# A change to a kernel

A Trainium2 kernel in Tile. Each change is traced through the code before it is run; then its result is given, and at the end why.

## The inputs

From the reference program:

~~~python
D_MODEL = 1024
BATCH = 1
SEQ = 512
DEPTH = 2
POOL_WINDOWS = (2, 4, 8, 16)
POOL_GROUPS = len(POOL_WINDOWS)
POOL_GROUP_DIM = D_MODEL // 8
POOL_DIM = POOL_GROUPS * POOL_GROUP_DIM
POOL_WMAX = max(POOL_WINDOWS)
HEAD_DIM = 64
N_Q_HEADS = D_MODEL // 128
N_KV_HEADS = 2
GQA_GROUP = N_Q_HEADS // N_KV_HEADS
ATTN_DIM = N_Q_HEADS * HEAD_DIM
KV_DIM = N_KV_HEADS * HEAD_DIM
WINDOW = 128
BLOCK = 128
ROPE_THETA = 500000.0
ROT_DIM = HEAD_DIM // 4
N_BRANCHES = 2
IN_DIM = POOL_DIM + ATTN_DIM + 2 * KV_DIM + N_BRANCHES * D_MODEL
D_FF = 2816
EPS = 1e-6
kernel_name = "hybrid_pool_swa_macaron"
_drawn_inputs = setup_inputs
def setup_inputs(seed: int = 0) -> dict:
    key = jax.random.key(seed)
    ks = jax.random.split(key, 17)
    f32 = jnp.float32
    def w(k, shape, fan_in):
        return jax.random.normal(k, shape, f32) * (fan_in ** -0.5)
    def gain(k, shape):
        return 1.0 + 0.05 * jax.random.normal(k, shape, f32)
    L = DEPTH
    return {
        "x": jax.random.normal(ks[0], (BATCH, SEQ, D_MODEL), f32),
        "ln_ffn1": gain(ks[1], (L, D_MODEL)),
        "w_ffn1_gu": w(ks[2], (L, D_MODEL, 2 * D_FF), D_MODEL),
        "w_ffn1_down": w(ks[3], (L, D_FF, D_MODEL), D_FF),
        "ln_mix": gain(ks[4], (L, D_MODEL)),
        "w_in": w(ks[5], (L, D_MODEL, IN_DIM), D_MODEL),
        "pool_w": w(ks[6], (L, POOL_GROUPS, POOL_GROUP_DIM, POOL_GROUP_DIM), POOL_GROUP_DIM),
        "pool_scale": 1.0 + 0.1 * jax.random.normal(ks[7], (L, POOL_DIM), f32),
        "w_pool_branch": w(ks[8], (L, POOL_DIM, D_MODEL), POOL_DIM),
        "q_norm": gain(ks[9], (L, HEAD_DIM)),
        "k_norm": gain(ks[10], (L, HEAD_DIM)),
        "sinks": 0.5 * jax.random.normal(ks[11], (L, N_Q_HEADS), f32),
        "w_attn_branch": w(ks[12], (L, ATTN_DIM, D_MODEL), ATTN_DIM),
        "w_out": w(ks[13], (L, D_MODEL, D_MODEL), D_MODEL),
        "ln_ffn2": gain(ks[14], (L, D_MODEL)),
        "w_ffn2_gu": w(ks[15], (L, D_MODEL, 2 * D_FF), D_MODEL),
        "w_ffn2_down": w(ks[16], (L, D_FF, D_MODEL), D_FF),
    }
def setup_inputs(seed=0):
    import zlib
    import numpy as np
    out = dict(_drawn_inputs(seed))
    spreads = {}
    factors = {'q_norm': 8.0, 'k_norm': 8.0, 'sinks': 49.945}
    for name, (base, spread) in spreads.items():
        noise = np.random.default_rng([zlib.crc32(name.encode()), seed]).standard_normal(out[name].shape)
        drawn = base * np.exp(spread * noise) if base else spread * noise
        out[name] = __import__('jax').numpy.asarray(drawn.astype(out[name].dtype))
    for name, factor in factors.items():
        out[name] = (out[name] * factor).astype(out[name].dtype)
    return out
~~~

## The kernel

This version passes the check below. Parts that the changes do not touch are left out, as marked.

~~~python
import math
from contextlib import ExitStack
import numpy as np
import concourse.bass as bass
import concourse.tile as tile
from concourse import mybir
from concourse._compat import with_exitstack
F32 = mybir.dt.float32
F32R = mybir.dt.float32r
BF16 = mybir.dt.bfloat16
I32 = mybir.dt.int32
AF = mybir.ActivationFunctionType
# ... lines 13 to 15 left out
P = 128
L = 2
S = 512
# ... lines 19 to 21 left out
HT = S // 2
ORDER = ("a11", "s1", "s2", "a12", "s3", "s4", "a22")
B11, T1, T2, T3, T4, B21, B22 = range(7)
TS = T2, T3, T4
AT = {"a11": 0, "s1": 1, "s2": 2, "a12": 0, "s3": 1, "s4": 2, "a22": 0}
OF = {"a11": B11, "s1": T1, "s2": T2, "a12": B21, "s3": T3, "s4": B22, "a22": T4}
NB = S // P
HQ = 8
HKV = 2
G = 4
HD = 64
ROT = 16
EPS = 1e-6
WIN = (2, 4, 8, 16)
CH = 1024
NEG = -1e30
TB = 6
RAW = 7
HI, LO = 4, 3
# ... lines 41 to 47 stand in the diff
    l_s3=30, h_s4=30, a22=31, l_s4=31, h_a22=32, l_a22=32,
)
C_ID = 0
C_LQ = C_ID + P
C_LT = C_LQ + P
C_COS = C_LT + P
C_SIN = C_COS + NB * ROT
C_WC = C_SIN + NB * ROT
C_N = C_WC + 4 * 16
def _consts():
    c = np.zeros((P, C_N), np.float32)
    i = np.arange(P)
    c[:, C_ID:C_ID + P] = np.eye(P)
# ... lines 61 to 69 left out
    for g, w in enumerate(WIN):
# ... lines 71 to 82 left out
class Parts:
    def __init__(self, parts):
        self.parts = parts
    def tile(self, *args, **kw):
        self.parts.append(self.parts.pop(0))
        return self.parts[-1]
# ... lines 89 to 95 left out
def trunk(ctx, tc, x0, xT, consts, vecs, rows, w_g4, w_g3, w_d8, w_d6, w_kv, w_uq, w_pool, w_gate, w_br, w_out, out):
# ... lines 97 to 99 left out
    cp, rw, xp = pool("cp", 1, side="right"), pool("rw", RAW, side="right"), pool("xp", 1, side="right")
    tp, sp = pool("tp", TB, side="right"), pool("sp", 2, side="right")
# ... lines 102 to 118 left out
    def temp(name, dt=F32):
        return tp.tile([P, S], dt, name=name, tag="t")
    def halves(t):
        return t.rearrange("p (i t) -> p i t", t=HT)
    unsettled, slow = [], []
    def settle():
        while unsettled:
            unsettled.pop(0)()
            tick()
    def tick(n=1):
        for _ in range(min(n, len(slow))):
            slow.pop(0)()
    def halve(hi, lo, src):
        nc.scalar.copy(out=hi, in_=src)
        unsettled.append(lambda: nc.vector.tensor_tensor(out=lo, in0=src, in1=hi.bitcast(F32), op=ALU.subtract))
    def split(hi, lo, src, scale=None):
        if scale is None:
            nc.scalar.copy(out=hi, in_=src)
            nc.vector.tensor_tensor(out=lo, in0=src, in1=hi.bitcast(F32), op=ALU.subtract)
# ... lines 138 to 142 left out
    class Weights:
        def __init__(self):
# ... lines 145 to 147 left out
            for l in range(L):
                for f in range(2):
# ... lines 150 to 160 left out
                    for gi, (at, group) in enumerate(groups(plain)):
# ... lines 162 to 173 left out
                        else:
                            w = w_d6[l, f]
                            cols = slice(0, CH), slice(CH, 3 * S)
                            self.block(lambda h, k, c, w=w: w[h, k][:, cols[c]], (CH, S), ORDER)
        def add(self, kind, n, src=None, more=None, of=None):
# ... lines 179 to 183 left out
        def block(self, w, sizes, order, start=False, between=(), moved=False):
            name, first = {}, len(self.loads)
# ... lines 186 to 206 left out
            c["raw"] = rw.tile([P, CH], F32, name="raw")
# ... lines 208 to 229 left out
                        c["raw"] = self.sums.tile([P, CH], F32, name="sums")
# ... lines 231 to 240 left out
        def high(self, upto):
            while len(self.hi) < min(upto, self.summed):
                c = self.plan[len(self.hi)]
                self.hi.append(wh_.tile([P, CH], F32R, name="wh"))
                nc.scalar.copy(out=self.hi[-1][:, :c["n"]], in_=c["raw"][:, :c["n"]])
                c["uses"] -= 1
        def low(self, upto):
            while len(self.lo) < min(upto, len(self.hi)):
                i = len(self.lo)
                c, n = self.plan[i], self.plan[i]["n"]
                self.lo.append(wl_.tile([P, CH], F32R, name="wl"))
# ... lines 252 to 260 left out
        def parts_of_first(self, k):
            c = self.plan[0]
            if k == 0:
                self.hi.append(wh_.tile([P, CH], F32R, name="wh"))
                self.lo.append(wl_.tile([P, CH], F32R, name="wl"))
            cols = slice(k * c["n"] // 2, (k + 1) * c["n"] // 2)
# ... lines 267 to 283 left out
        nc.tensor.matmul(pt, wh, ah, start=i == 0, stop=False)
        nc.tensor.matmul(pt, wh, al, start=False, stop=False)
        nc.tensor.matmul(pt, wl, ah, start=False, stop=i == n - 1)
    def gemm(pt, terms, hooks={}):
# ... lines 288 to 291 left out
    def pairs(w, acts, base=0):
        cols = [slice((base + k) * P, (base + k + 1) * P) for k in range(len(acts))]
        return [(w[0][:, c], w[1][:, c], *a) for c, a in zip(cols, acts)]
    def rsqrt_steps(y, v):
        t = sp.tile(list(v.shape), F32, name="rs_t%d" % math.prod(v.shape[1:]))
        steps = [
# ... lines 298 to 311 left out
    class Norm:
# ... lines 313 to 318 left out
        def opened(self):
            if self.one is None:
                self.one = {i: [xl.tile([P, 4, HT], F32R, name="xg", tag=f"{t}{side}") for side in range(2)]
                            for i, t in ((B11, "b11"), (T1, "t1"))}
                self.two = [xl.tile([P, 2, 4, HT], F32R, name="xg2", tag=f"b2{side}") for side in range(2)]
                self.more, self.keep = {}, {}
# ... lines 325 to 339 left out
        def feed(self, q, i, pt):
            self.opened()
            for k in range(2):
                for b in range(2):
                    at = k * HT + b * P
# ... lines 345 to 347 left out
            def scaled(xg):
                for k in range(2):
                    cols, n = slice(k * HT, (k + 1) * HT), 2 * q + k
# ... lines 351 to 367 left out
        def t3(self, j):
            self.keep[4, j] = t = self.place(1, 2, j, F32)
            nc.vector.tensor_tensor(out=t, in0=self.keep[2, j], in1=self.keep[1, j], op=ALU.subtract)
        def t2(self, j):
            t = self.keep[0, j]
            nc.vector.scalar_tensor_tensor(
                out=t, in0=t, scalar=-1.0, in1=self.keep[4, j], op0=ALU.mult, op1=ALU.subtract
# ... lines 375 to 378 left out
        def t4(self, j):
            u = temp("t4")
            nc.vector.scalar_tensor_tensor(
                out=u, in0=self.keep[0, j], scalar=-1.0, in1=self.keep[3, j], op0=ALU.mult, op1=ALU.subtract
            )
            halve(*self.both(T4, j), u)
        def first(self, j, src, scale):
            d = temp("d")[:, :HT]
            nc.vector.tensor_tensor(out=d, in0=src[:, :HT], in1=src[:, HT:], op=ALU.subtract)
            split(*self.of(T1, j), d, scale=scale)
        def others(self, j, src, xg, scale):
            t, u = temp("t23"), temp("t4")[:, :HT]
            nc.vector.scalar_tensor_tensor(
                out=t[:, HT:], in0=src[:, HT:], scalar=scale, in1=xg[:, HT:], op0=ALU.mult, op1=ALU.add
            )
            tick()
            nc.vector.scalar_tensor_tensor(
                out=t[:, :HT], in0=src[:, :HT], scalar=scale, in1=t[:, HT:], op0=ALU.mult, op1=ALU.subtract
            )
            tick()
            nc.vector.scalar_tensor_tensor(
                out=u, in0=t[:, :HT], scalar=-1.0, in1=xg[:, :HT], op0=ALU.mult, op1=ALU.subtract
            )
            tick()
            split(*self.of(T2, j), t[:, :HT])
            split(*self.of(T3, j), t[:, HT:])
            split(*self.of(T4, j), u)
        def split_plain(self, k, b12, src):
            g = self.gain[:, k:k + 1]
            self.opened()
            if k < 4:
                split(*self.of(B11, k), src[:, :HT], scale=g)
                split(*(t[:, k, :] for t in b12), src[:, HT:], scale=g)
            else:
                split(*(t[:, :, k - 4, :] for t in self.two), halves(src), scale=g)
        def square(self, k, src, acc):
            if k == 0:
                nc.scalar.activation(out=acc, in_=src, func=AF.Square)
            else:
                sq = temp("sq")
                nc.scalar.activation(out=sq, in_=src, func=AF.Square)
                nc.vector.tensor_tensor(out=acc, in0=acc, in1=sq, op=ALU.add)
        def squares(self, d, b):
            nc.scalar.activation(
                out=temp("sq"), in_=x[:, b, d * S:(d + 1) * S], func=AF.Square, accum_out=self.part[:, d, b:b + 1]
            )
        def sums(self, acc=None, pt=None):
            v = sp.tile([P, NB], F32, name="rs_v")
            if acc is not None:
# ... lines 428 to 432 left out
            nc.vector.tensor_scalar(
                out=v, in0=pt[:, :NB], scalar1=1.0 / D, scalar2=EPS, op0=ALU.mult, op1=ALU.add
# ... lines 435 to 438 left out
            slow.append(lambda: nc.vector.tensor_scalar(
                out=self.nrstd, in0=self.rstd, scalar1=-1.0, scalar2=None, op0=ALU.mult
# ... lines 441 to 443 left out
    def due(bank=None):
        if pend:
            pend.pop(0)(bank)
    def left(nm):
        last = [(lambda bank, q=q: nm.feed(q, 0, bank)) for q in (2, 3)]
        step = lambda f: [(lambda bank, j=j: f(j)) for j in range(2)]
        if nm.mixer:
            pend.extend([lambda bank, j=j: [nm.b12(j), nm.t3(j)] for j in range(2)] + last + step(nm.t1) + step(nm.t2))
        else:
            pend.extend(step(nm.t3) + step(nm.t2) + last)
        pend.extend(step(nm.t3_split) + step(nm.t4))
    def feeds(nm, *banks):
        feed = lambda q, t, at: lambda: nm.feed(q, t, banks[at][:, 0, :])
        mid = {
            ("s3", 0, 1): feed(0, 0, 0), ("s3", 1, 1): feed(1, 0, 1), ("s4", 1, 0): feed(2, 1, 0),
            ("s4", 1, 1): feed(3, 1, 1), ("a22", 0, 1): feed(0, 1, 0), ("a22", 1, 0): feed(1, 1, 1),
        }
# ... lines 461 to 467 stand in the diff
            pt, first = bank[kind], kind in ("a11", "s1", "a12") or kind == "s4" and C is Dd
            k0 = 0
# ... lines 470 to 480 stand in the diff
                            mid[kind, c, q, k]()
                    if (kind, c, q) in mid:
                        settle()
                        mid[kind, c, q]()
                k0 += kn
                if c < len(sizes) - 1:
                    W.prep()
            after = steps[kind](pt[:, :, :n])
            settle()
            W.prep()
            if after:
                after()
        roles.reverse()
        if len(roles) > 2:
            order_.reverse()
# ... lines 496 to 502 left out
    class Down:
        def __init__(self, turn, op_of, f_of, aside_of, coef, nxt, last=False):
            f, ops, turns = {}, {}, []
            def high(name, src, n):
                ops[name] = op_of(name)
                hi, lo = (ops[name][:, i, :, :n] for i in range(2))
                nc.scalar.copy(out=hi, in_=src)
                ops[name, "low"] = lambda: nc.vector.tensor_tensor(
                    out=lo, in0=src, in1=hi.bitcast(F32), op=ALU.subtract
                )
            def low(name):
                ops.pop((name, "low"))()
            def turned(src, i, t, n):
# ... lines 516 to 520 left out
                if i == 0 and t == 1:
                    f["b"] = f_of("b")[:, :, :n]
                    nc.scalar.copy(out=f["b"], in_=pt)
                elif i == 0:
                    high("a11", pt, n)
                    f["a"] = f_of("a")[:, :, :n]
                    nc.vector.tensor_tensor(out=f["a"], in0=pt, in1=f["b"], op=ALU.subtract)
                    high("s1", f["a"], n)
                elif t == 1:
                    f["c"] = f_of("c")[:, :, :n]
                    nc.scalar.copy(out=f["c"], in_=pt)
                    nc.vector.scalar_tensor_tensor(
                        out=f["a"], in0=f["a"], scalar=-1.0, in1=f["c"], op0=ALU.mult, op1=ALU.subtract
                    )
                    high("s2", f["a"], n)
                else:
                    high("a12", pt, n)
                    ops["t4"] = lambda: nc.vector.scalar_tensor_tensor(
                        out=f["a"], in0=f["a"], scalar=-1.0, in1=pt, op0=ALU.mult, op1=ALU.subtract
                    )
            def flush():
                if turns:
                    turned(*turns.pop(0))
            def down(n, final, roles, more={}):
                jn = n // P
                def add(t, d, c):
                    def go(pt):
                        y = x[:, 2 * t:2 * t + 2, d * S:(d + 1) * S]
                        nc.vector.scalar_tensor_tensor(out=y, in0=pt, scalar=c, in1=y, op0=ALU.mult, op1=ALU.add)
                    return go
                def whole(t, d, qs=range(2)):
                    if not final:
                        return
                    for q in qs:
                        b = 2 * t + q
                        if last:
                            nc.sync.dma_start(
                                out=out[b * P:(b + 1) * P, d * S:(d + 1) * S], in_=x[:, b, d * S:(d + 1) * S]
                            )
                        else:
                            nxt.squares(d, b)
                def aside():
                    t, d, c, pt, half = pend_x[0]
                    nc.scalar.activation(out=half, in_=pt, func=AF.Copy, scale=c)
                def gathered():
                    t, d, _, _, half = pend_x.pop(0)
                    nc.gpsimd.dma_start(out=x[:, 2 * t:2 * t + 2, d * S:(d + 1) * S], in_=half, accum_op=ALU.add)
                pend_x = []
                def a11(pt):
                    pend_x.append((0, 0, coef, pt, aside_of(0)))
                    return flush
                def s1(pt):
                    pend_x.append((1, 1, -coef, pt, aside_of(1)))
                    nc.vector.tensor_tensor(out=f["b"], in0=f["c"], in1=f["b"], op=ALU.subtract)
                def s2(pt):
                    add(1, 0, coef)(pt)
                def a12(pt):
                    add(0, 0, coef)(pt)
                    low("s4")
# ... lines 580 to 598 stand in the diff
                    ("s2", 1, 0): lambda: [low("s3"), gathered()], ("a12", 0, 1): lambda: high("s4", f["c"], n),
                    ("s3", 0, 0): lambda: ops.pop("t4")(), ("s3", 1, 0): lambda: high("a22", f["a"], n),
                    ("s4", 0, 0): lambda: low("a22"),
                }
                mid.update(more)
# ... lines 604 to 612 stand in the diff
    def ffn(ctx, nm, nxt, last):
        op = ctx.enter_context(tc.tile_pool(name="op", bufs=1, reuse_waits="tile"))
        fp = ctx.enter_context(tc.tile_pool(name="fp", bufs=1, reuse_waits="tile"))
        ep = ctx.enter_context(tc.tile_pool(name="ep", bufs=1, reuse_waits="tile"))
        sums = ctx.enter_context(tc.tile_pool(name="sums", bufs=2, reuse_waits="tile"))
        pf = ctx.enter_context(tc.tile_pool(name="pf", bufs=1, space=PSUM, reuse_waits="tile"))
        three = [pf.tile([P, 2, S], F32, name=f"mm{i}") for i in range(3)]
        turn = pf.tile([P, 2, S], F32, name="pt")
        roles = [three[i] for i in order_]
        wide = lambda name: ep.tile([P, 2, S], F32, name=name)
        rs = lambda b: nm.rstd[:, b:b + 1]
        nrs = lambda b: nm.nrstd[:, b:b + 1]
        count = [0]
        dn = Down(
            turn, lambda name: op.tile([P, 2, 2, S], F32R, name="op", tag=f"op{AT[name]}"),
            lambda name: fp.tile([P, 2, S], F32, name="f" + name), lambda i: wide("pu"[i]), 0.5, nxt, last,
        )
        def block(n, i, order, mid):
# ... lines 631 to 633 left out
            def a11(pt):
                nc.scalar.copy(out=r, in_=pt)
                if W.sums is None:
                    open_sums(sums)
                return dn.flush
            def s1(pt):
                tile_["p"] = wide("p")[:, :, :n]
                nc.scalar.copy(out=tile_["p"], in_=pt)
                if nm.rstd is None:
                    nm.sums()
            def s2(pt):
                tile_["u"] = wide("u")[:, :, :n]
                for q in range(2):
                    nc.scalar.copy(out=tile_["u"][:, q, :], in_=pt[:, q, :])
            def a12(pt):
# ... lines 649 to 652 left out
            def s3(pt):
                nc.vector.tensor_tensor(out=tile_["p"], in0=tile_["p"], in1=pt, op=ALU.add)
            def s4(pt):
# ... lines 656 to 659 left out
                def rest():
                    for q in range(2):
                        nc.vector.scalar_tensor_tensor(
                            out=v[:, q, :], in0=v[:, q, :], scalar=nrs(q + 2), in1=u[:, q, :],
                            op0=ALU.mult, op1=ALU.mult,
                        )
                return rest
            def a22(pt):
                for q in range(2):
                    nc.vector.scalar_tensor_tensor(
                        out=r[:, q, :], in0=pt[:, q, :], scalar=nrs(q), in1=r[:, q, :], op0=ALU.mult, op1=ALU.mult
                    )
            steps = dict(a11=a11, s1=s1, s2=s2, a12=a12, s3=s3, s4=s4, a22=a22)
            strassen(
                roles, order, n, (2, 2), lambda kind, k, q: [t[:, q * P:(q + 1) * P] for t in nm.of(OF[kind], k)],
                steps, mid,
            )
            dn.turns.append((r, i, 0, n))
            dn.turned(tile_["p"], i, 1, n)
        def plain(n, xt, acc, later):
            b12 = [sums.tile([P, 4 * HT], F32R, name="sums").rearrange("p (k t) -> p k t", k=4) for _ in range(2)]
            part = lambda k: xt[k // 4][:, k % 4, :]
            A, C, Dd = roles
# ... lines 683 to 693 left out
            nc.vector.tensor_scalar(out=ngain, in0=nm.gain[:, 0:4], scalar1=-1.0, scalar2=None, op0=ALU.mult)
            xgs = []
            def scaled(j):
                if j < 4:
                    xgs.append(temp("xg"))
# ... lines 699 to 701 left out
            def other(j):
# ... lines 703 to 707 left out
            for j in range(2):
                pts = [t[:, q, :n] for t in ((A, C) if j == 0 else (Dd, turn)) for q in range(2)]
                gates = gates if j else pts
                for c in range(4):
                    wh, wl = (t[:, :2 * n].rearrange("p (k f) -> p k f", k=2) for t in W.take("plain"))
                    for k in range(2):
                        kt = 2 * c + k
                        for b in range(NB):
                            half = b // 2
                            cols = slice(b % 2 * P, (b % 2 + 1) * P)
                            a = nm.of((B11, None, B21, B22)[2 * (kt // 4) + half], kt % 4) if kt >= 4 or not half else [
                                t[:, kt, :] for t in b12]
                            ah, al = (t[:, cols] for t in a)
# ... lines 721 to 739 left out
            for h, name in ((1, "p"), (0, "r0")):
                u = wide(name)[:, :, :n]
                for q in range(2):
                    nc.vector.scalar_tensor_tensor(
                        out=u[:, q, :], in0=pts[2 * h + q], scalar=rs(2 * h + q), in1=act[h][:, q, :],
                        op0=ALU.mult, op1=ALU.mult,
                    )
                dn.turns.append((u, 0, h, n))
        xt = acc = None
        if nm is first:
            xt = [op.tile([P, 4, S], F32, name="op", tag=f"op{i}") for i in range(2)]
            acc = op.tile([P, S], F32, name="op", tag="op2")
            later = begin(xt)
        for gi, (_, group) in enumerate(groups(nm is first)):
            for i, n in enumerate(group):
                if nm is first and gi == i == 0:
                    plain(n, xt, acc, later)
                else:
                    mid = {}
                    if i:
                        at = "s2" if nm is first and gi == 0 else "s1"
                        mid[at, 0, 1], mid[at, 1, 1] = lambda: dn.low("a11"), lambda: dn.low("s1")
                    if nm is first:
                        if gi == 0:
                            mid["s1", 1, 1] = dn.flush
                    elif gi == i == 0:
                        mid = {at: due for at in (
                            ("a11", 0, 0), ("a11", 0, 1), ("a11", 1, 0), ("s1", 0, 0), ("a12", 0, 0), ("a12", 0, 1),
                            ("s3", 0, 1), ("s4", 0, 0),
                        )}
                        mid["a12", 1, 0] = lambda: None
                        mid["s1", 1, 0] = lambda: due(turn[:, 0, :])
                        mid["s2", 0, 0] = lambda: due(roles[2][:, 0, :])
                    block(n, i, ORDER, mid)
            dn.down(n, gi == 2, roles)
    @with_exitstack
    def mix(ctx, l, nm, nxt):
        scope = lambda name, bufs=1: ctx.enter_context(tc.tile_pool(name=name, bufs=bufs, reuse_waits="tile"))
        up, mp, ap, zp, sums_ = scope("up"), scope("mp"), scope("ap"), scope("zp"), scope("sums", 2)
        banks = ExitStack()
        pm = banks.enter_context(tc.tile_pool(name="pm", bufs=1, space=PSUM, reuse_waits="tile"))
        three = [pm.tile([P, 2, S], F32, name=f"mm{i}") for i in range(3)]
        side_bank = [pm.tile([P, S], F32, name=n) for n in ("pt_tp", "pt_pv")]
        roles = [three[i] for i in order_]
# ... lines 784 to 788 left out
        nm.twelve = [zp.tile([P, 4, HT], F32R, name="b12", tag=t) for t in ("u", "d")]
        rs = mp.tile([P, NB, HQ], F32, name="hrs")
        ssq = mp.tile([P, NB, HQ], F32, name="hss")
        qkv = mp.tile([P, 5, S], F32, name="qkv")
        kT = qkv[:, 2, :]
        kv = qkv[:, 0:2, :].rearrange("p i (b f) -> p (i b) f", b=2).rearrange("p b (g d) -> p b g d", g=4)
        step_v = mp.tile([P, NB - 1, HKV, HD], F32, name="step_v")
        us = up.tile([P, len(WIN), S], F32, name="us")
        qT, tiles, out = {}, {}, {}
        qs = lambda b: tiles["q"][:, b, :].rearrange("p (h d) -> p h d", h=HQ)
        nsink = sp.tile([P, HQ], F32, name="nsink")
        def window(g):
            w, cur, step = WIN[g], us[:, g, :], 1
            while step < w:
                nx = temp("win")
# ... lines 804 to 806 left out
            yield
            nc.vector.tensor_tensor(
                out=cur[:, 0:16], in0=cur[:, 0:16], in1=cst[:, C_WC + g * 16:C_WC + (g + 1) * 16], op=ALU.mult
            )
            d = us[:, g, :]
            nc.vector.scalar_tensor_tensor(out=d, in0=cur, scalar=1.0 / w, in1=d, op0=ALU.mult, op1=ALU.subtract)
            yield
            dh, dl = temp("dh", F32R), temp("dl", F32R)
            nc.scalar.copy(out=dh, in_=d)
            yield
            nc.vector.tensor_tensor(out=dl, in0=d, in1=dh.bitcast(F32), op=ALU.subtract)
            yield
            pt = side_bank[0] if g < 3 else roles[2][:, 0, :]
            gemm(pt, [(*(t[:, g * P:(g + 1) * P] for t in tiles["w_pool"]), dh, dl)])
            r = us[:, g, :]
            nc.scalar.activation(out=r, in_=pt, func=AF.Copy, scale=vec[:, l, 3 * KT + g:3 * KT + g + 1])
            yield
        def forms(src):
            view = lambda k, t: src[:, 2 * k:2 * k + 2, t * HT:(t + 1) * HT]
            b11, b12, b21, b22 = view(0, 0), view(0, 1), view(1, 0), view(1, 1)
            at = dict(a11=b11, s2=b11, s3=b12, a12=b21, a22=b21, s4=b22)
            home = dict(a11=(0, 0), s1=(0, 1), s2=(1, 0), a12=(1, 1), s3=(2, 0), s4=(2, 1), a22=(0, 0))
            made = {}
            def high(kind):
                made[kind] = [nm.place(side, *home[kind]).rearrange("p (k t) -> p k t", k=2) for side in range(2)]
                nc.scalar.copy(out=made[kind][0], in_=at[kind])
            def low(kind):
# ... lines 834 to 840 stand in the diff
            def minus(t, other):
                nc.vector.scalar_tensor_tensor(out=t, in0=t, scalar=-1.0, in1=other, op0=ALU.mult, op1=ALU.subtract)
            steps = dict(s1=s1, s3=s3, s2=lambda: minus(b11, b12), a22=lambda: minus(b21, b11))
            for kind in ORDER:
                steps["h_" + kind] = lambda kind=kind: high(kind)
# ... lines 846 to 852 stand in the diff
            tiles["w_pool"] = [t[:, side * S:(side + 1) * S] for side in range(2)]
            split(*tiles["w_pool"], praw)
            yield
        def rotate(z, n, cos, sin):
            shape = [*z.shape[:-1], ROT]
            ra = sp.tile(shape, F32, name="ra", tag="ra")
            rb = sp.tile(shape, F32, name="rb", tag="rb")
            nc.vector.tensor_tensor(out=ra, in0=z[..., 0:ROT], in1=cos, op=ALU.mult)
            nc.vector.tensor_tensor(out=rb[..., 0:8], in0=z[..., 8:16], in1=sin[..., 0:8], op=ALU.mult)
            nc.vector.tensor_tensor(out=rb[..., 8:16], in0=z[..., 0:8], in1=sin[..., 8:16], op=ALU.mult)
            nc.vector.tensor_tensor(out=z[..., 0:ROT], in0=ra, in1=rb, op=ALU.add)
        def sums(z, out):
            sq = temp("hsq")[:, :math.prod(out.shape[1:]) * HD].rearrange("p (h d) -> p h d", d=HD)
# ... lines 866 to 873 left out
        def later_rms(r, s):
            nc.vector.tensor_scalar(out=s, in0=s, scalar1=1.0 / HD, scalar2=EPS, op0=ALU.mult, op1=ALU.add)
            slow.extend(rsqrt_steps(r, s))
        def keys():
            z, s = kv[:, :, 0:HKV, :], sp.tile([P, NB, HKV], F32, name="hsk")
# ... lines 879 to 881 left out
            nc.vector.tensor_tensor(out=step_v, in0=kv[:, 1:, HKV:, :], in1=kv[:, :-1, HKV:, :], op=ALU.subtract)
            yield
            tick(len(slow))
            nc.vector.tensor_tensor(out=z, in0=z, in1=bc(r, HD, 3), op=ALU.mult)
            nc.vector.tensor_tensor(out=z, in0=z, in1=bc(bc(gains[1], HKV), NB), op=ALU.mult)
# ... lines 887 to 889 left out
            yield
        def norms():
            for bs in ((0, 1), (2, 3)):
                for b in bs:
                    sums(qs(b), ssq[:, b, :])
                if bs[0]:
                    later_rms(rs, ssq)
                    slow.append(lambda: nc.vector.tensor_scalar(
                        out=rs, in0=rs, scalar1=HD ** -0.5, scalar2=None, op0=ALU.mult
                    ))
                yield
            tick(len(slow))
            yield
        def heads(i, b):
            z = temp("z").rearrange("p (h d) -> p h d", h=HQ)
            nc.vector.tensor_tensor(out=z, in0=qs(b), in1=bc(gains[0], HQ), op=ALU.mult)
            rotate(z, HQ, *(bc(cst[:, c + b * ROT:c + (b + 1) * ROT], HQ) for c in (C_COS, C_SIN)))
            yield
            pt = side_bank[0]
# ... lines 909 to 912 left out
            if i == 0:
                pk = side_bank[1]
                for n in range(NB):
                    nc.tensor.transpose(
                        pk[:, n * P:(n + 1) * P], kv[:, n, 0:2, :].rearrange("p h d -> p (h d)"), ident
                    )
            yield
            if i == 0:
                nc.scalar.copy(out=kT, in_=pk)
            qT[b] = qkv[:, 3 + i % 2, :].rearrange("p (j t) -> p j t", j=G)
            nc.scalar.copy(out=qT[b], in_=pt.rearrange("p (j t) -> p j t", j=G))
            yield
        def attend(b, jp):
            js = slice(2 * jp, 2 * jp + 2)
            lo = max(b * P - P, 0)
            sl = slice(b * P, (b + 1) * P)
            group = [slice(h * HD, (h + 1) * HD) for h in range(HKV)]
            sc = roles[2].rearrange("p i (j t) -> p (i j) t", t=2 * P)
            for j in range(2):
                for h, pr in enumerate(group):
                    nc.tensor.matmul(
                        sc[:, 2 * h + j, (0 if b else P):], qT[b][pr, 2 * jp + j, :], kT[pr, lo:(b + 1) * P],
# ... lines 935 to 937 left out
            if b:
                nc.scalar.copy(out=s, in_=sc[:, :, 0:P])
            else:
                nc.vector.memset(s, NEG)
            yield
# ... lines 943 to 950 left out
            nc.vector.scalar_tensor_tensor(
                out=four(nm_), in0=four(m), scalar=-1.0, in1=scale[:, :, js], op0=ALU.mult, op1=ALU.mult
            )
            nc.vector.tensor_tensor(out=four(nm_), in0=four(nm_), in1=four(nsink)[:, :, js], op=ALU.min)
            es = sp.tile([P, G], F32, name="es")
            nc.vector.tensor_tensor(out=four(es), in0=four(nm_), in1=four(sinks)[:, :, js], op=ALU.add)
            yield
            den = sp.tile([P, G], F32, name="den")
            for j in range(G):
                nc.scalar.activation(
                    out=s[:, j, :], in_=s[:, j, :], func=AF.Exp, bias=nm_[:, j:j + 1],
                    scale=scale[:, j // 2, 2 * jp + j % 2:2 * jp + j % 2 + 1], accum_out=den[:, j:j + 1],
                )
            nc.scalar.activation(out=es, in_=es, func=AF.Exp)
            yield
            nc.vector.tensor_tensor(out=den, in0=den, in1=es, op=ALU.add)
            nc.vector.reciprocal(out=den, in_=den)
            yield
            for j in range(G):
                nc.scalar.activation(out=s[:, j, :], in_=s[:, j, :], func=AF.Copy, scale=den[:, j:j + 1])
            yield
            pt = side_bank[0]
            for j in range(G):
                nc.tensor.transpose(pt[:, j * P:(j + 1) * P], s[:, j, :], ident)
            pt = pt.rearrange("p (j t) -> p j t", j=G)
            p0 = temp("p0").rearrange("p (j t) -> p j t", j=G)
            yield
            nc.scalar.copy(out=p0, in_=pt)
# ... lines 979 to 1003 stand in the diff
                *(attend(turn_of[n // HKV], n % HKV) for n in range(NB * HKV)), *(window(g) for g in range(len(WIN)))]
        beside = {}
        for g, at in zip(work, [(1, 2), (4, 17), *HEADS, *ATT, *POOL]):
            for t in at:
                beside.setdefault(t, []).append(lambda g=g: next(g))
        pooled, steps_ = forms(us)
        for k, t in FORMS.items():
            beside.setdefault(t, []).append(steps_[k])
        def side(t):
            for f in beside.pop(t, ()):
                f()
        operand = lambda kind, k, q: [t[:, q * P:(q + 1) * P] for t in nm.of(OF[kind], k)]
# ... lines 1016 to 1020 left out
        def turned_u(src, half):
            for q in range(2):
                pt = side_bank[q]
                for g in range(4):
                    nc.tensor.transpose(pt[:, g * P:(g + 1) * P], src[:, q, g * P:(g + 1) * P], ident)
                at = half * HT + q * P
                nc.scalar.copy(out=us[:, :, at:at + P], in_=pt.rearrange("p (g t) -> p g t", g=4))
        def keys_values():
            _, C, Dd = roles
            pts = {b: (C if b >= 2 else Dd)[:, b % 2, :2 * P] for b in range(NB)}
            settle()
            due(side_bank[1])
            for c, bs in enumerate(((0, 1, 2, 3), (2, 3, 0, 1))):
                w = W.take("kv")
                for b in bs:
                    for k in range(4):
                        cols = slice(k * 2 * P, (k + 1) * 2 * P)
# ... lines 1038 to 1041 left out
                        ah, al = (t[:, b % 2 * P:(b % 2 + 1) * P] for t in a)
                        for j, (s, m) in enumerate(((ah, w[0]), (ah, w[1]), (al, w[0]))):
                            nc.tensor.matmul(
                                pts[b], s, m[:, cols], start=c == k == j == 0, stop=c == 1 and k == 3 and j == 2,
# ... lines 1046 to 1051 left out
                    if c == 1 and b % 2:
                        tick(len(slow))
                        for i in (b - 1, b):
                            nc.scalar.activation(
                                out=kv[:, i].rearrange("p h d -> p (h d)"), in_=pts[i], func=AF.Copy, scale=rsb(i)
                            )
                W.prep()
            nc.vector.tensor_scalar(out=nsink, in0=sinks, scalar1=-1.0, scalar2=None, op0=ALU.mult)
        def queries():
            t = {}
            def a11(pt):
                tiles["q"] = ap.tile([P, 4, S], F32, name="q", tag="al")
                t["r"], t["u"] = (tiles["q"][:, 2 * i:2 * i + 2, :] for i in range(2))
                nc.scalar.copy(out=t["r"], in_=pt)
                open_sums(sums_)
                return keys_values
            def s1(pt):
                t["p"] = z_tile("up", "r")
                nc.scalar.copy(out=t["p"], in_=pt)
            def s2(pt):
                nc.scalar.copy(out=t["u"], in_=pt)
            def a12(pt):
                add(t["r"], t["r"], pt)
                scaled(t["r"], t["r"], rsb)
            def s3(pt):
                add(t["p"], t["p"], pt)
                scaled(t["p"], t["p"], lambda q: nrs(q + 2))
            def s4(pt):
                add(t["u"], t["u"], pt)
                scaled(t["u"], t["u"], lambda q: rsb(q + 2))
            def a22(pt):
# ... lines 1083 to 1085 left out
            mid = {
                ("a11", 0, 0): due, ("a11", 0, 1): due, ("a11", 1, 0): lambda: [due(side_bank[0]), nm.sums()],
                ("s1", 0, 0): due, ("s1", 0, 1): due, ("s2", 0, 1): lambda: next(key_), ("s4", 0, 1): lambda: next(key_),
                ("a12", 0, 0): due, ("a12", 0, 1): due, ("s3", 0, 0): due, ("s3", 0, 1): due,
                ("s4", 1, 1): lambda: next(norm_), ("a22", 0, 0): lambda: turned_u(t["p"], 1), ("a22", 0, 1): lambda: side(-2),
            }
            steps = dict(a11=a11, s1=s1, s2=s2, a12=a12, s3=s3, s4=s4, a22=a22)
            strassen(roles, ORDER, S, (2, 2), operand, steps, mid)
            return t["d"]
        def gates(i, pair, left_over):
            t = {}
            def tile_of(k):
                if i == 0:
                    return z_tile("z" + k, k)
                tag = dict(r="b110", p="t10", u="t11", d="b20")[k]
                shape = [P, 8 if k == "d" else 4, HT]
                full = xl.tile(shape, F32, name="z" + k, tag=tag)[:, :4, :]
                return full.rearrange("p (q a) t -> p q (a t)", q=2)
            def a11(pt):
                t["r"] = tile_of("r")
                nc.scalar.copy(out=t["r"], in_=pt)
            def s1(pt):
                t["p"] = tile_of("p")
                nc.scalar.copy(out=t["p"], in_=pt)
            def s2(pt):
                t["u"] = tile_of("u")
                add(t["u"], t["p"], pt)
            def a12(pt):
                add(t["r"], t["r"], pt)
            def s3(pt):
                add(t["p"], t["p"], pt)
            def s4(pt):
                add(t["u"], t["u"], pt)
            def a22(pt):
                t["d"] = tile_of("d")
                nc.scalar.copy(out=t["d"], in_=pt)
            steps, mid = {}, {}
            for n, (kind, f) in enumerate(zip(ORDER, (a11, s1, s2, a12, s3, s4, a22))):
                at = 14 * i + 2 * n
                steps[kind] = lambda pt, f=f, at=at: [side(at + 1), f(pt)][1]
                mid[kind, 0, 1] = lambda at=at: side(at)
            if left_over is not None:
                mid["s1", 0, 0] = lambda: turned_u(left_over, 0)
            strassen(pair, ORDER, S, (2, 2), operand, steps, mid)
# ... lines 1130 to 1133 left out
        def branch(i, t, pt, acts, w, between):
            for c in range(2):
                for q in range(2):
                    for k in range(2):
                        ah, al = (a[:, (2 * t + q) * P:(2 * t + q + 1) * P] for a in acts[2 * c + k])
                        cols = slice(k * S, (k + 1) * S)
                        for j, (s, m) in enumerate(((ah, w[c][0]), (ah, w[c][1]), (al, w[c][0]))):
                            nc.tensor.matmul(
                                pt[:, q, :], s, m[:, cols], start=c == k == j == 0, stop=c == k == 1 and j == 2,
# ... lines 1143 to 1147 left out
        pair = roles[:2]
        z = []
        for i in range(2):
            z.append(gates(i, pair, left_over if i == 0 else None))
        of = dict(r=rsb, u=lambda q: rsb(q + 2), p=lambda q: nrs(q + 2), d=nrs)
        todo = [(0, "r"), (1, "u"), (0, "u"), (1, "r"), (0, "p"), (0, "d"), (1, "p"), (1, "d")]
        def opened(n):
            for _ in range(n):
                i, k = todo.pop(0)
                sigmoid(z[i][k], of[k])
        spare = {}
        def aside(kind):
            if not spare:
                both = xl.tile([P, 8, HT], F32, name="va", tag="b21")
                flat = lambda t: t.rearrange("p (q a) t -> p q (a t)", q=2)
                spare.update(a11=flat(both[:, :4, :]), s1=flat(both[:, 4:, :]))
# ... lines 1164 to 1187 stand in the diff
            [pair[0], pair[1], roles[2]], ORDER, S, (2,),
            lambda kind, k, q: [t[:, k, q * P:(q + 1) * P] for t in pooled[kind]],
            {kind: gated(n, kind) for n, kind in enumerate(ORDER)}, mid,
        )
        assert not beside, beside
        banks.close()
        order_.reverse()
        pf = ctx.enter_context(tc.tile_pool(name="pf", bufs=1, space=PSUM, reuse_waits="tile"))
        three = [pf.tile([P, 2, S], F32, name=f"mm{i}") for i in range(3)]
        turn = pf.tile([P, 2, S], F32, name="pt")
        roles = [three[i] for i in order_]
        place = {"a11": ("qkv", mp), "s1": ("b21", xl), "s2": ("ah", ap), "a12": ("qkv", mp), "s3": ("al", ap),
                 "s4": ("ah", ap), "a22": ("qkv", mp)}
# ... lines 1201 to 1204 left out
        spare = up.tile([P, 4, S], F32, name="aside", tag="us")
        dn = Down(
            turn, op_of, lambda name: z_tile("f" + name, dict(b="p", a="d", c="u")[name]),
            lambda i: spare[:, 2 * i:2 * i + 2, :], 1.0, nxt,
        )
        for i in range(2):
            w = [W.take("br") for _ in range(2)]
            for t in (1, 0):
                pt = roles[2 if t else 1]
                def between(i=i, t=t):
                    opened(bool(todo))
                    if i and t:
                        dn.turned(z[0]["r"], 0, 0, S)
                        dn.low("a11")
                    if not t:
                        W.prep()
                branch(i, t, pt, [(out["ah"][:, k, :], out["al"][:, k, :]) for k in range(4)], w, between)
# ... lines 1222 to 1224 left out
                nc.vector.tensor_tensor(out=v, in0=pt, in1=v, op=ALU.mult)
# ... lines 1226 to 1228 left out
        dn.turns.append((z[1]["r"], 1, 0, S))
        dn.down(S, True, roles, {("a11", 0, 0): lambda: dn.low("s1"), ("a11", 0, 1): lambda: dn.turned(z[1]["u"], 1, 1, S)})
    gain = lambda l, i: vec[:, l, i * KT:(i + 1) * KT]
    nm = first = Norm(gain(0, 0))
    def begin(xt):
# ... lines 1234 to 1236 left out
        for k in range(KT):
            xk = xt[k // 4][:, k % 4, :]
            if k == 3:
                nc.gpsimd.tensor_copy(out=xk[:, 0:1], in_=W.loads[0]["raw"][:, 0:1])
            nc.sync.dma_start(out=xk, in_=xT[k * P:(k + 1) * P, :])
            if k < 2:
                c = W.loads[0]
                cols = slice(k * c["n"] // 2, (k + 1) * c["n"] // 2)
                nc.sync.dma_start(out=c["raw"][:, cols], in_=c["src"][:, cols])
            elif k % 2 == 0:
                W.issue(next(loads))
        for c in loads:
            if c is W.loads[4]:
                nc.gpsimd.tensor_copy(out=c["raw"][:, 0:1], in_=W.loads[2]["raw"][:, 0:1])
# ... lines 1251 to 1255 left out
        def later():
            b = rows_left.pop(0)
            nc.sync.dma_start(out=x[:, b, :], in_=x0[b * P:(b + 1) * P, :])
        return later
# ... lines 1260 to 1267 left out
def _pack(i):
# ... lines 1269 to 1294 left out
    kv, uq, gate, br, wo = [], [], [], [], []
# ... lines 1296 to 1327 left out
~~~

## The check

Each version is built for the chip and then run in the instruction-level simulator with its race detector on. The run must end, and the outputs must be finite and agree with the reference within bounds. A version can fail by a data race, a semaphore race, a deadlock, NaN or inf, wrong values, a read of memory that it has not written, or a refusal by the build. The simulator fills memory that was never written with NaN and refuses most reads of bytes that still belong to an earlier tile. Tile gives a tile its slot at its first write; tiles of one tag take their slots in the order in which the code first writes them, while other ready work may be reordered; a deadlock over slots is found when the kernel is built.

## Change 1, to the kernel above

~~~diff
--- before.py
+++ after.py
@@ -41,7 +41,7 @@
 WARM = 20
 START = 3
 HEADS = ((-2, 0, 0), (1, 4, 4), (6, 10, 10), (10, 13, 13))
-ATT = tuple(tuple(START + 3 * n + d for d in (0, 1, 2, 3, 4, 5, 6, 7, 9, 10, 11)) for n in range(8))
+ATT = tuple(tuple(START + 3 * n + d for d in (0, 1, 2, 3, 4, 5, 6, 7, 9, 10, 11)[:11 if n % 2 else 8]) for n in range(8))
 POOL = ((2, 3, 16, 18, 19), (9, 12, 20, 21, 22), (15, 18, 20, 23, 25), (20, 21, 22, 24, 26))
 FORMS = dict(
     h_a11=23, l_a11=24, s1=24, h_s1=25, l_s1=26, s3=27, s2=28, h_s2=28, h_a12=28, l_s2=29, l_a12=30, h_s3=29,
@@ -461,7 +461,7 @@
         if not nm.mixer:
             mid["a22", 1, 1] = lambda: [nm.t1(j) for j in range(2)]
         return mid
-    def strassen(roles, order, n, sizes, operand, steps, mid={}):
+    def strassen(roles, order, n, sizes, operand, steps, mid={}, apart=None):
         A, C, Dd = roles if len(roles) > 2 else (*roles, roles[1])
         bank = {"a11": A, "s2": A, "s3": A, "a22": A, "s1": C, "s4": C, "a12": Dd}
         for kind in order:
@@ -470,11 +470,13 @@
             for c, kn in enumerate(sizes):
                 wh, wl = (t[:, :kn * n].rearrange("p (k f) -> p k f", k=kn) for t in W.take(kind))
                 for q in range(2):
+                    other = apart is not None and kind == "a22" and q == 1
+                    to, new = (apart, True) if other else (pt, first)
                     for k in range(kn):
                         ah, al = operand(kind, k0 + k, q)
                         for j, (s, m) in enumerate(((ah, wh), (ah, wl), (al, wh))):
                             nc.tensor.matmul(
-                                pt[:, q, :n], s, m[:, k, :], start=first and c == k == j == 0,
+                                to[:, q, :n], s, m[:, k, :], start=new and c == k == j == 0,
                                 stop=c == len(sizes) - 1 and k == kn - 1 and j == 2, skip_group_check=True,
                             )
                         if (kind, c, q, k) in mid:
@@ -580,19 +582,31 @@
                     whole(0, 0)
                 def s3(pt):
                     add(1, 1, -coef)(pt)
+                    if ends:
+                        minus(1, pt[:, 1, :])
                     whole(1, 1)
                 def s4(pt):
                     add(1, 0, coef)(pt)
                     whole(1, 0)
                     if final:
                         W.sums = None
+                def minus(q, src, cols=slice(0, S)):
+                    y = x[:, q, S:2 * S][:, cols]
+                    nc.vector.scalar_tensor_tensor(out=y, in0=src, scalar=-coef, in1=y, op0=ALU.mult, op1=ALU.add)
                 def a22(pt):
-                    y = x[:, 0:2, S:2 * S]
-                    for q in range(2):
-                        nc.vector.scalar_tensor_tensor(
-                            out=y[:, q, :], in0=pt[:, q, :], scalar=-coef, in1=y[:, q, :], op0=ALU.mult, op1=ALU.add
-                        )
-                        whole(0, 1, [q])
+                    if not ends:
+                        for q in range(2):
+                            minus(q, pt[:, q, :])
+                            whole(0, 1, [q])
+                        return
+                    for i, queue in enumerate((nc.scalar, nc.sync)):
+                        cols = slice(i * HT, (i + 1) * HT)
+                        minus(1, roles[2][:, 1, cols], cols)
+                        queue.dma_start(out=out[P:2 * P, S:2 * S][:, cols], in_=x[:, 1, S:2 * S][:, cols])
+                def upper():
+                    minus(0, roles[0][:, 0, :])
+                    whole(0, 1, [0])
+                ends = final and last
                 mid = {
                     ("a11", 1, 0): lambda: low("s2"), ("s1", 0, 0): aside, ("s1", 0, 1): lambda: [low("a12"), gathered()],
                     ("s2", 0, 1): lambda: [high("s3", f["b"], n), aside()],
@@ -604,9 +618,11 @@
                 if final and not last:
                     mid.update(feeds(nxt, roles[2], turn))
                     left(nxt)
+                if ends:
+                    mid["a22", 1, 0] = upper
                 strassen(
                     roles, ORDER, S, (2, jn - 2), lambda kind, k, q: [ops[kind][:, i, q, k * P:(k + 1) * P] for i in range(2)],
-                    dict(a11=a11, s1=s1, s2=s2, a12=a12, s3=s3, s4=s4, a22=a22), mid,
+                    dict(a11=a11, s1=s1, s2=s2, a12=a12, s3=s3, s4=s4, a22=a22), mid, roles[2] if ends else None,
                 )
             self.turns, self.turned, self.flush, self.low, self.down = turns, turned, flush, low, down
     @with_exitstack
@@ -834,7 +850,7 @@
                 hi, lo = made[kind]
                 nc.vector.tensor_tensor(out=lo, in0=at[kind], in1=hi.bitcast(F32), op=ALU.subtract)
             def s1():
-                at["s1"] = temp("d").rearrange("p (k t) -> p k t", k=2)
+                at["s1"] = mp.tile([P, S], F32, name="d", tag="praw").rearrange("p (k t) -> p k t", k=2)
                 nc.vector.tensor_tensor(out=at["s1"], in0=b11, in1=b12, op=ALU.subtract)
             def s3():
                 nc.vector.tensor_tensor(out=b12, in0=b22, in1=b12, op=ALU.subtract)
@@ -846,7 +862,7 @@
                 steps["l_" + kind] = lambda kind=kind: low(kind)
             return made, steps
         def pool_weights():
-            praw = mp.tile([P, S], F32, name="praw")
+            praw = mp.tile([P, S], F32, name="praw", tag="praw")
             nc.sync.dma_start(out=praw, in_=w_pool[l])
             yield
             t = xl.tile([P, 4, HT], F32R, name="w_pool", tag="b111").rearrange("p k t -> p (k t)")
@@ -979,25 +995,29 @@
             yield
             p1 = temp("p1").rearrange("p (j t) -> p j t", j=G)
             nc.vector.tensor_tensor(out=p1, in0=p0, in1=bc(cst[:, C_LT:C_LT + P], G), op=ALU.mult)
-            yield
-            pv = side_bank[1]
+            if jp == 0:
+                first_of[b] = p0, p1
+            yield
+            pv = side_bank[1].rearrange("p (i t) -> p i t", i=2)
             pairs_of = lambda t, h: t[:, 2 * h:2 * h + 2, :].rearrange("p j t -> p (j t)")
-            if b:
+            for i, (a0, a1) in enumerate((first_of.pop(b), (p0, p1))):
+                if b:
+                    for h, pr in enumerate(group):
+                        nc.tensor.matmul(pv[pr, i, :], kv[:, b - 1, 2 + h, :], pairs_of(a0, h), start=True, stop=False)
                 for h, pr in enumerate(group):
-                    nc.tensor.matmul(pv[pr, :2 * P], kv[:, b - 1, 2 + h, :], pairs_of(p0, h), start=True, stop=False)
-            for h, pr in enumerate(group):
-                v = kv[:, 0, 2 + h, :] if b == 0 else step_v[:, b - 1, h, :]
-                nc.tensor.matmul(pv[pr, :2 * P], v, pairs_of(p1, h), start=b == 0, stop=True)
+                    v = kv[:, 0, 2 + h, :] if b == 0 else step_v[:, b - 1, h, :]
+                    nc.tensor.matmul(pv[pr, i, :], v, pairs_of(a1, h), start=b == 0, stop=True)
             yield
             if "ah" not in out:
                 out.update((t, ap.tile([P, 4, S], F32R, name=t, tag=t)) for t in ("ah", "al"))
-            o = pv[:, :2 * P].rearrange("p (j t) -> p j t", j=2)
-            nc.scalar.copy(out=out["ah"][:, js, sl], in_=o)
+            o = side_bank[1].rearrange("p (j t) -> p j t", j=4)
+            nc.scalar.copy(out=out["ah"][:, :, sl], in_=o)
             yield
             nc.vector.tensor_tensor(
-                out=out["al"][:, js, sl], in0=o, in1=out["ah"][:, js, sl].bitcast(F32), op=ALU.subtract
-            )
-            yield
+                out=out["al"][:, :, sl], in0=o, in1=out["ah"][:, :, sl].bitcast(F32), op=ALU.subtract
+            )
+            yield
+        first_of = {}
         key_, norm_, weigh = keys(), norms(), pool_weights()
         turn_of = (0, 2, 3, 1)
         work = [norm_, weigh, *(heads(i, b) for i, b in enumerate(turn_of)),
@@ -1164,24 +1184,31 @@
                 spare["s2"] = flat(xl.tile([P, 4, HT], F32, name="vb", tag="b111"))
             return spare[kind]
         HOME = dict(a12=(0, "r", "a11"), s3=(1, "u", "s1"), s4=(0, "u", "s2"), a22=(1, "r", None))
+        later = []
         def gated(n, kind):
             def go(pt):
                 if kind in ("a11", "s1", "s2"):
                     nc.scalar.copy(out=aside(kind), in_=pt)
                     side(29 + n)
-                    opened(1)
+                    opened(kind == "s1")
                     return
                 i, k, other = HOME[kind]
                 y = z[i][k]
+                def times(pt):
+                    if i:
+                        nc.vector.scalar_tensor_tensor(out=y, in0=pt, scalar=-1.0, in1=y, op0=ALU.mult, op1=ALU.mult)
+                    else:
+                        nc.vector.tensor_tensor(out=y, in0=pt, in1=y, op=ALU.mult)
                 if other:
                     add(aside(other), aside(other), pt)
-                    pt = aside(other)
+                    later.append(lambda: times(aside(other)))
+                else:
+                    later.pop(0)()
+                    times(pt)
                 side(29 + n)
-                if i:
-                    nc.vector.scalar_tensor_tensor(out=y, in0=pt, scalar=-1.0, in1=y, op0=ALU.mult, op1=ALU.mult)
-                else:
-                    nc.vector.tensor_tensor(out=y, in0=pt, in1=y, op=ALU.mult)
-                opened(kind != "s4")
+                if kind != "a12":
+                    later.pop(0)() if other else None
+                opened(1)
             return go
         mid = {("a11", 0, 0): lambda: side(28)}
         strassen(
~~~

### Trace

1. The hunks in order.
- `ATT`: even `n` (jp = 0) gets 8 steps; odd `n` (jp = 1) keeps 11.
- `strassen`: new argument `apart`; for `a22`, q = 1 the matmuls go to `apart` with their own start.
- `Down.down`: with `ends`, `s3` subtracts `pt[:, 1, :]` from `x[:, 1, S:2S]`; `upper` handles q = 0; `a22` reads `roles[2][:, 1, cols]` and stores two halves from the scalar and sync queues.
- `forms.s1`: `at["s1"]` leaves tag "t" (pool `tp`, 6 slots) for tag "praw" of `mp` (1 slot); `praw` gets that tag explicitly.
- `attend`: jp = 0 leaves `p0, p1` in `first_of[b]`; jp = 1 runs both pairs into `side_bank[1]` and writes four head slots of `ah`, `al`.
- `gated`: `times` is deferred through `later`; the `opened` calls move.

2. Does jp = 0 reach the store into `first_of` in 8 steps? The deciding lines 935 to 950 are partly left out. Counting back from the end: the passing code calls `next` 11 times, and the printed yields after the `p1` multiply are four: after `p1`, after the matmuls, after the `ah` copy, after `al`. The yield after `p1` is therefore number 8 if the body has 11 yields. The printed yields are: memset, `es`, Exp, reciprocal, scale, transpose, `p0` copy, `p1`, matmuls, `ah`, `al`, which is 11. More than 11 would leave `al` unwritten in the passing code, so none is hidden. `first_of[b] = p0, p1` runs in step 8, at offset 7.

3. The pairing: `attend(turn_of[n // HKV], n % HKV)` gives n = 2m jp 0 and n = 2m+1 jp 1 of one b. The store comes at time 3+6m+7, the `pop` at 3+6m+3+9 = 6m+15. The key is present.

4. Slots of tag "t". `p0` is first written at offset 6 (the `nc.scalar.copy`), `p1` at offset 7, and both are last read by the pv matmuls, except for b = 0 (n = 0 and 1), where the pv matmuls skip `p0` and its last read is the `p1` multiply. Earlier both were read at offset 9 (for b = 0 only `p1`). Now jp = 0 holds them until time 6m+15 (for m = 0 only `p1`).
- n=0: p0 at 9, freed at 10; p1 at 10, freed at 15. n=1: p0 at 12, freed at 13; p1 at 13, freed at 15.
- n=2: 15, 16, freed at 21. n=3: 18, 19, freed at 21.
- n=4: 21, 22, freed at 27. n=5: 24, 25, freed at 27.
- n=6: 27, 28, freed at 33. n=7: 30, 31, freed at 33.

Within one time, `beside` runs in the order of `work`: heads, attends by n, windows, forms. At 15, n=1's matmuls precede n=2's copy, so four is the attention peak.

5. The other users of "t", from `POOL` and `window`. Step 1 allocates the "win" temps, whose last one `cur` lives until step 2. Step 3 takes `dh`, step 4 takes `dl`, and step 5 frees both.
- g=0: cur 2 to 3; dh 16, dl 18, freed at 19.
- g=1: wins at 9, cur until 12; dh 20, dl 21, freed at 22.
- g=2: three wins at 15, cur until 18; dh 20, dl 23, freed at 25.
- g=3: four wins at 20, cur until 21; dh 22, dl 24, freed at 26.
- `z` of `heads` is written at 10 for i=3 and at 6 for i=2; by position its transposes (lines 909 to 912, left out) fall at 13 and 10.

6. Live counts in program order.
- Time 9 to 10: z(i=2), p0, two wins; then z(i=3), p0, p1, cur1: 4.
- Time 12: z, p1 of n=0, cur1, p0 of n=1: 4, then cur1 goes. Time 13: z goes first, p1 arrives: 3.
- Time 15: 1 plus a chain of wins, at most two live: 3. Time 16: p0, p1, cur2, dh0: 4.
- Time 18: p0 of n=3 makes 5; window 0 takes dl0, 6; window 2 then frees cur2, 5. Time 19: p1 of n=3 makes 6; the gemm of window 0 frees two, 4.
- Time 20: four attention tiles, dh1 makes 5, dh2 makes 6. Window 3 step 1 then needs `nx = temp("win")`, a seventh.

7. Can a slot come free at time 20 without that write? The four attention tiles are freed by n=3's pv matmuls. These read p0, p1 (written), `kv`, `step_v`, and need `side_bank[1]`, last read by n=1's `al` at time 17. They take no new "t" tile. The matmuls are on `nc.tensor` and the win write is on `nc.vector`, so the scheduler can issue them ahead of their place at time 21 while the win write waits for a slot. The matmuls depend on nothing written after time 20. The excess in program order is thus not a cycle; the wait resolves.

8. Later times. After 21: dh1, dh2, cur3, p0 of n=4, dl1: 5. Time 22: p1 makes 6, the gemm frees two, dh3: p0, p1, dh2, dh3. Time 23 dl2: 5. Time 24: p0 of n=5 makes 6, dl3 a seventh. The release comes from window 2's gemm (time 25), which reads dh2, dl2 and writes `side_bank[0]`, last read by n=5's `p0` copy at time 24, which holds its slot. It is free to run. Time 25: p1 of n=5 precedes in tag order only after dl3; live p0, p1, p0, dh3, dl3, then p1: 6. `at["s1"]` at 24 no longer counts. `praw` was last read by `split` at 17, so its slot is free; same shape, no growth. Times 27 to 33 hold at most four. Any temps inside `W` and `sigmoid` are left out.

9. PSUM in `attend`: per `i`, h = 0 and h = 1 use partitions 0–63 and 64–127, different quadrants. The Trainium skill, "PSUM — Partial Sum Buffer", states that a start clears the bits but not the data of the bank. Group i = 0 is complete before i = 1 starts, so columns 0–255 keep their values. `o` has j = 2i + j, matching the old `js`. `ah` is last written at 34 and `al` at 35, unchanged.

10. The final `down`. Bank A after `s3` holds S3sum; the old `a22` added on top and subtracted coef·(S3sum + a22). Now q = 1 subtracts S3sum in `s3` and a22 alone from Dd, whose last reader is `a12`; `s4` uses C, as `C is Dd` is false with three roles. Start is set at c = k = j = 0. `roles.reverse()` comes after the steps, so `roles[2]` is Dd and `roles[0]` is A. `upper` runs at ("a22", 1, 0), when q = 0 is complete. `[P, 2, S]` F32 puts each q in its own bank. Columns S:2S of rows P:2P go out in two disjoint halves, each after its `minus`; no `whole` also writes them.

11. `gated`: a12 appends; s3 appends and pops a12's; s4 appends and pops s3's; a22 pops s4's and runs its own. Each closure has its own `i`, `y`, `other`. Sigmoid must precede `times`. Lines 1164 on above the hunk do not show earlier `opened` calls, so take none: s1 opens (0,r), a12 opens (1,u), s3 multiplies (0,r) and opens (0,u), s4 multiplies (1,u) and opens (1,r), a22 multiplies (0,u) and (1,r). All are opened first. Five are opened in total, as before: three plus a12, s3, a22 was six. The count is corrected: old six, new five, leaving three, and `between` runs four times with `opened(bool(todo))`. The order is (0,d) at i=0,t=1, (1,p) at i=0,t=0, (1,d) at i=1,t=1. The assignment of `v` is left out; by the names, t=1 needs p and t=0 needs d, and each is open by then.

12. No certain fault is found. The riskiest change is the longer hold of `p0, p1` in six slots, with seven wanted at times 20 and 24; it closes because the pv matmuls and window 2's `gemm` need no new "t" tile. A build deadlock remains possible if left-out temps add to the count. The forecast is a pass.

Verdict before the run: it passes the check (chance of passing: 62 in 100).

### Result

The version passed the check.

## Why change 1 passed

A near version deadlocked:

~~~text
DeadlockException: Deadlock detected!
Tile p1_4409 (needed by I-4410, InstTensorTensor from kernel.py::82) is waiting for a slot of tag 't' of pool 'tp' (bufs=6); all of that tag's slots are held by d_4387, dh_4322, dl_4323, p0_4223, p0_4346, p1_4304.
Tile raw_4467 (needed by I-4468, InstDMACopy from kernel.py::82) is waiting for a slot of tag 'raw' (without tag= or offset=, a tile's tag is its name) of pool 'rw' (bufs=7); all of that tag's slots are held by raw_4022, raw_4136, raw_4166, raw_4204, raw_4252, raw_4362, raw_4395.
If the tiles on a line above must be live at the same time, raise bufs= for their tag or give some of them another tag.
[cut]
~~~

From that version to this one:

~~~diff
--- before.py
+++ after.py
@@ -851,5 +851,5 @@
                 nc.vector.tensor_tensor(out=lo, in0=at[kind], in1=hi.bitcast(F32), op=ALU.subtract)
             def s1():
-                at["s1"] = temp("d").rearrange("p (k t) -> p k t", k=2)
+                at["s1"] = mp.tile([P, S], F32, name="d", tag="praw").rearrange("p (k t) -> p k t", k=2)
                 nc.vector.tensor_tensor(out=at["s1"], in0=b11, in1=b12, op=ALU.subtract)
             def s3():
@@ -863,5 +863,5 @@
             return made, steps
         def pool_weights():
-            praw = mp.tile([P, S], F32, name="praw")
+            praw = mp.tile([P, S], F32, name="praw", tag="praw")
             nc.sync.dma_start(out=praw, in_=w_pool[l])
             yield
~~~

The tight place is tag "t" of pool `tp`, six slots (`TB = 6`). The change keeps the jp = 0 `p0, p1` in `first_of[b]` until the jp = 1 pv matmuls, and those matmuls also read the jp = 1 `p1`.

By `ATT`, `POOL` and `FORMS`, five slots are held when attend n = 5 writes `p1` at time 25: `p0`, `p1` of n = 4, `p0` of n = 5, and `dh`, `dl` of window 3. Window 2's `dh` and `dl` are not among them only because its `gemm`, which the code places after this write at time 25, has to run early to give window 3's `dl` a slot at time 24. `p1` takes the sixth.

In the near version `at["s1"] = temp("d")`, written at `s1=24`, held that sixth slot. The message lists d_4387, dh_4322, dl_4323, p0_4223, p0_4346, p1_4304, with p1_4409 waiting; the match to n = 4, n = 5 and window 3 is likely, from the id order. The three attention tiles cannot go before p1_4409 is written. Why `l_s1` or window 3's `gemm` freed nothing depends on left-out lines. The `raw` wait is likely a consequence.

The rule comes from the message: tiles of one tag that must be live together may not exceed `bufs`. The line that holds is `mp.tile([P, S], F32, name="d", tag="praw")`; that slot's last reader, `split(*tiles["w_pool"], praw)`, comes at time 17. The deadlock gave no program. A chip run of this version: not run.

The trace in hindsight. The forecast was right. Step 8 decided it: six tiles at time 25, with `at["s1"]` out of tag "t". Step 12 credited only the pv matmuls and window 2's `gemm`, not the "praw" tag that the near run shows to be needed.

False: step 8, "Time 22: p1 makes 6". Window 3's `cur` is last read at 21, so four are held after 21 and `p1` makes 5. Also false: step 11, "Five are opened in total, as before"; the old code opened six, as the step's next sentence corrects.

The result settles that the waits at times 20 and 24 resolve and that left-out temps do not deadlock the build. Steps 2 and 5 rested on left-out lines; step 11 guessed "`between` runs four times" and which gate each `t` uses.

To carry over. When a change holds tiles of a shared tag longer so that one later step reads them all, count the tag's live tiles at the first write of the last tile that step needs, including short temps written just before. That count must fit `bufs` without relying on a release whose dependencies were not traced.
